# A change to a kernel

A Trainium2 kernel in Tile. Each change is traced through the code before it is run; then its result is given, and at the end why.

## The inputs

From the reference program:

~~~python
D_MODEL = 1024
BATCH = 1
SEQ = 512
DEPTH = 2
N_MIXERS = 3
GRID_W = 64
EPS = 1e-6
N_HEADS = 16
HEAD_DIM = D_MODEL // N_HEADS
N_KV_HEADS = 4
Q_BLOCK = 128
ROPE_THETA = 10000.0
HY_ORDER = 2
HY_EMB_DIM = 33
HY_FILTER_WIDTH = 64
HY_FAST_DECAY = 0.3
HY_SLOW_DECAY = 1.5
HY_TARGET = 1e-2
S5_GROUP = 16
S5_GROUPS = D_MODEL // S5_GROUP
S5_STATE = 64
S5_DT_MIN = 1e-3
S5_DT_MAX = 1e-1
D_FF = 2816
DEPTH_2 = 1
HEAD_DIM_2 = 64
N_HEADS_SWA = D_MODEL // (2 * HEAD_DIM_2)
N_KV_SWA = max(1, N_HEADS_SWA // 4)
N_HEADS_FOX = D_MODEL // (2 * HEAD_DIM_2)
WINDOW = 128
BLOCK = 128
D_FF_2 = ((8 * D_MODEL // 3 + 127) // 128) * 128
CONV_WIDTH = 3
NEG = -1e30
Q_A = N_HEADS_SWA * HEAD_DIM_2
KV_A = N_KV_SWA * HEAD_DIM_2
Q_B = N_HEADS_FOX * HEAD_DIM_2
F_B = N_HEADS_FOX
D_IN = Q_A + 2 * KV_A + 3 * Q_B + F_B
D_MIX = Q_A + Q_B
_drawn_inputs = setup_inputs
def setup_inputs(seed=0):
    out = dict(first_inputs(seed))
    for name, value in second_inputs(seed + 1).items():
        if name != "x":
            out[name + "_2"] = value
    return out
def setup_inputs(seed=0):
    import zlib
    import numpy as np
    out = dict(_drawn_inputs(seed))
    spreads = {}
    factors = {'norm1_g': 4.119,
     'norm2_g': 6.176,
     'final_g': 2.676,
     'attn_q_gain': 8.0,
     'attn_k_gain': 8.0,
     'hy_conv_b': 4.703,
     'hy_f_b1': 4.968,
     'hy_f_b2': 3.024,
     'hy_f_freq': 8.0,
     'ffn_conv_b': 8.0,
     'g_attn_2': 6.253,
     'sinks_2': 198.89,
     'g_mlp_2': 3.548,
     'conv_b_2': 8.0}
    for name, (base, spread) in spreads.items():
        noise = np.random.default_rng([zlib.crc32(name.encode()), seed]).standard_normal(out[name].shape)
        drawn = base * np.exp(spread * noise) if base else spread * noise
        out[name] = __import__('jax').numpy.asarray(drawn.astype(out[name].dtype))
    for name, factor in factors.items():
        out[name] = (out[name] * factor).astype(out[name].dtype)
    return out
~~~

## The kernel

This version passes the check below. Parts that the changes do not touch are left out, as marked.

~~~python
import math
from contextlib import ExitStack
import numpy as np
import concourse.bass as bass
import concourse.tile as tile
from concourse import mybir
F32 = mybir.dt.float32
F32R = mybir.dt.float32r
AF = mybir.ActivationFunctionType
ALU = mybir.AluOpType
AX = mybir.AxisListType.X
P = 128
D = 1024
L = 512
KC = D // P
NF = 22
EPS = 1e-6
NEG = -1e30
HYE = [(0, 0), (1, 0), (0, 1), (1, 1), (2, 0), (0, 2), (1, 2), (2, 1), (0, 3), (1, 3), (2, 2), (2, 3)]
HYB = ["ka", "qa0", "qa1", "v0", "qa2", "v1", "qa3", "kb0", "qb0", "kb1", "qb1", "kb2", "qb2", "kb3", "qb3"]
PSUM = bass.MemoryType.PSUM
HALVES = ((0, 256), (256, 512))
VEC = [
# ... lines 24 to 30 left out
VOFF = {}
# ... lines 32 to 35 left out
NVEC = _o
class Build:
    def __init__(self, ctx, tc, a):
        self.ctx, self.tc, self.nc, self.a = ctx, tc, tc.nc, a
        self.bg = []
        self.later = []
        self.per_tick = 1
        self.fill = []
        self.made = {}
        self.late = None
        self.nt = 3
    def v(self, name, i=0, n=1):
        o, _ = VOFF[name]
        return self.vec[:, o + i : o + i + n]
    def tick(self):
        for _ in range(min(self.per_tick, len(self.bg))):
            self.bg.pop(0)()
    def pump(self, n):
        while n > 0 and self.fill:
            if next(self.fill[0], None) is None:
                self.fill.pop(0)
            else:
                n -= 1
    def need(self, key):
        while key not in self.made:
            self.pump(1)
        return self.made.pop(key)
    def flush(self):
        while self.bg:
            self.bg.pop(0)()
    def split(self, raw, hi, lo, eng=None):
        self.nc.scalar.activation(hi, raw, AF.Copy)
        return (eng or self.nc.vector).tensor_tensor(lo, raw, hi, op=ALU.subtract)
    def raw(self):
        return self.wp.tile([P, 1024], F32, tag="raw", name="raw", bufs=4)
    def stream(self, ap, n):
        parts = {}
        def part(p):
            if p not in parts:
                w = min(8, n - 8 * p) * P
                raw = self.raw()[:, :w]
                self.nc.sync.dma_start(out=raw, in_=ap[:, p * 1024 : p * 1024 + w])
                hi = self.wp.tile([P, 1024], F32R, tag="whi", name="whi", bufs=3)
                lo = self.wp.tile([P, 1024], F32R, tag="wlo", name="wlo", bufs=3)
                last = self.split(raw, hi[:, :w], lo[:, :w])
                parts[p] = (hi, lo)
                with self.tc.issue_after(last.ins):
                    self.tick()
            return parts[p]
        def get(i, m=1):
            hi, lo = part(i // 8)
            o = (i % 8) * P
            return hi[:, o : o + m * P], lo[:, o : o + m * P]
        return get
    def mm3(self, out, lhs, rhs, start, stop):
        mm = self.nc.tensor.matmul
        mm(out, lhs[0], rhs[0], start=start, stop=False)
        mm(out, lhs[0], rhs[1], start=False, stop=False)
        return mm(out, lhs[1], rhs[0], start=False, stop=stop)
    def lin_ps(self, name="lin"):
        return self.psl.tile([P, 512], F32, tag="lin", name=name)
    def psx(self, tag, bufs, dt=F32):
        return self.ps.tile([P, 512], dt, tag=tag, name=tag, bufs=bufs)
    def setup(self):
        nc, tc, ctx = self.nc, self.tc, self.ctx
        self.pp = ctx.enter_context(tc.tile_pool(name="pp", bufs=1))
        self.wp = ctx.enter_context(tc.tile_pool(name="wp", bufs=2))
        self.psl = ctx.enter_context(tc.tile_pool(name="psl", bufs=2, space=PSUM))
        pp = self.pp
        self.vec = pp.tile([P, NVEC], F32, name="vec")
        nc.sync.dma_start(out=self.vec, in_=self.a["vec"])
        self.ident = pp.tile([P, P], F32, name="ident")
        nc.sync.dma_start(out=self.ident, in_=self.a["ident"])
        self.identR = pp.tile([P, P], F32R, name="identR")
        nc.vector.tensor_copy(self.identR, self.ident)
        self.mean1 = pp.tile([P, 1], F32, name="mean1")
        self.ones = pp.tile([P, P], F32, name="ones")
        nc.vector.memset(self.ones, 1.0)
        nc.vector.memset(self.mean1, 1.0 / D)
        self.one = pp.tile([P, 1], F32, name="one")
        nc.vector.memset(self.one, 1.0)
        self.half = pp.tile([P, 16], F32, name="half")
        nc.vector.memset(self.half, -0.5)
        self.x = pp.tile([P, KC, L], F32, name="x")
        self.hh = pp.tile([P, KC, L], F32R, name="hh")
        self.hl = pp.tile([P, KC, L], F32R, name="hl")
        self.mod = [pp.tile([P, 48], F32, name=f"mod{i}") for i in range(3)]
        self.rn = pp.tile([P, 16], F32, name="rn")
        self.G = {}
    def silu_c(self, pool, nm):
        self.cb = pool.tile([P, D], F32, name="cb" + nm)
        self.nc.sync.dma_start(out=self.cb, in_=self.a[nm])
        self.nc.scalar.activation(self.cb, self.cb, AF.Silu)
    def ada_col(self, layer, m, r):
        nc = self.nc
        mod = self.mod[layer]
        nc.vector.scalar_tensor_tensor(
            out=r, in0=r, scalar=1.0, in1=self.cb, op0=ALU.mult, op1=ALU.mult, accum_out=mod[:, m : m + 1]
        )
        if m % 8 == 7:
            nc.vector.tensor_tensor(
                mod[:, m - 7 : m + 1], mod[:, m - 7 : m + 1], self.v(f"ada_b{layer}", m - 7, 8), op=ALU.add
            )
    def ada_tasks(self, layer, js, pool, eng=None, n=1):
        ms = [8 * j + i for j in js for i in range(8)]
        raw = {}
        def step(i):
            if i >= n:
                self.ada_col(layer, ms[i - n], raw.pop(i - n))
            if i < len(ms):
                raw[i] = pool.tile([P, D], F32, tag="araw", name="ada_raw", bufs=n)
                (eng or self.nc.sync).dma_start(out=raw[i], in_=self.a["ada_w"][layer, ms[i]])
        return [lambda i=i: step(i) for i in range(len(ms) + n)]
    def ada_first(self, m):
        r = self.raw()
        self.nc.sync.dma_start(out=r, in_=self.a["ada_w"][0, m])
        self.ada_col(0, m, r)
    def m(self, layer, j, kc):
        return self.mod[layer][:, j * 8 + kc : j * 8 + kc + 1]
    def gain(self, name, layer, j, gname, times=None):
        nc = self.nc
        t = self.pp.tile([P, 8], F32, name="G" + name)
        nc.vector.scalar_tensor_tensor(
            out=t, in0=self.mod[layer][:, j * 8 : j * 8 + 8], scalar=1.0, in1=self.v(gname, 0, 8),
            op0=ALU.add, op1=ALU.mult,
        )
        if times:
            nc.vector.tensor_tensor(t, t, self.v(times, 0, 8), op=ALU.mult)
        return t
    def sq_add(self, pool, m, t0, t1, ss, scale=None, key="ss"):
        nc = self.nc
        xa = self.x[:, m, t0:t1]
        sc = 1.0 if scale is None else scale
        if m == 0:
            nc.scalar.activation(ss[:, t0:t1], xa, AF.Square, scale=sc)
            return
        sq = pool.tile([P, 512], F32, tag="tmp", name="sq", bufs=self.nt)
        nc.scalar.activation(sq[:, : t1 - t0], xa, AF.Square, scale=sc)
        eng = nc.vector if m >= 6 else nc.gpsimd
        eng.tensor_tensor(ss[:, t0:t1], ss[:, t0:t1], sq[:, : t1 - t0], op=ALU.add)
    def rstd(self, ss, t0, second=None):
        nc = self.nc
        if t0 == 0:
            self.R = self.pp.tile([P, L], F32, tag="R", name="R", bufs=1)
        ps = self.lin_ps("ms")
        n = 2 if second is None else 4
        for i in range(n):
            src = ss if i < 2 else second[0]
            o = t0 + (i % 2) * P
            nc.tensor.matmul(ps[:, i : i + 1], src[:, o : o + P], self.mean1, start=True, stop=True)
        r = self.pp.tile([P, 4], F32, tag="r", name="r", bufs=2)
        nc.vector.tensor_scalar(r[:, 0:2], ps[:, 0:2], scalar1=EPS, scalar2=None, op0=ALU.add)
        nc.gpsimd.tensor_tensor(r[:, 0:2], r[:, 0:2], self.half[:, 0:2], op=ALU.pow)
        Rt = self.R[:, t0 : t0 + 256]
        outs = [(0, Rt)]
        if second is not None:
            nc.vector.tensor_tensor(r[:, 2:4], ps[:, 2:4], r[:, 0:2], op=ALU.mult)
            nc.vector.tensor_tensor(r[:, 2:4], r[:, 2:4], r[:, 0:2], op=ALU.mult)
            nc.vector.tensor_scalar(r[:, 2:4], r[:, 2:4], scalar1=EPS, scalar2=None, op0=ALU.add)
            nc.gpsimd.tensor_tensor(r[:, 2:4], r[:, 2:4], self.half[:, 0:2], op=ALU.pow)
            nc.vector.tensor_tensor(r[:, 2:4], r[:, 2:4], r[:, 0:2], op=ALU.mult)
            outs = [(2, Rt), (0, second[1])]
        def spread():
            res = None
            for c, out in outs:
                dg = self.pp.tile([P, 256], F32, tag="dg", name="dg", bufs=1)
                for i in range(2):
                    nc.vector.tensor_scalar(
                        dg[:, i * P : (i + 1) * P], self.ident, scalar1=r[:, c + i : c + i + 1], scalar2=None,
                        op0=ALU.mult,
                    )
                ps = self.lin_ps("rb")
                nc.tensor.matmul(ps[:, :256], self.ones, dg, start=True, stop=True)
                nc.scalar.activation(out, ps[:, :256], AF.Copy)
                res = res or ps
            return res[:, :256] if t0 == 0 else Rt
        return spread
    def make_h(self, r, t0, t1, G, sh):
        nc = self.nc
        for kc in range(KC):
            t = self.pp.tile([P, 256], F32, tag="ht", name="ht", bufs=3)
            xa, hh, hl = self.x[:, kc, t0:t1], self.hh[:, kc, t0:t1], self.hl[:, kc, t0:t1]
            if kc % 2:
                nc.gpsimd.tensor_tensor(t, xa, self.R[:, t0:t1], op=ALU.mult)
                nc.scalar.activation(t, t, AF.Identity, scale=G[:, kc : kc + 1], bias=sh(kc))
                self.split(t, hh, hl)
            else:
                nc.vector.scalar_tensor_tensor(
                    out=t, in0=xa, scalar=G[:, kc : kc + 1], in1=r, op0=ALU.mult, op1=ALU.mult
                )
                nc.scalar.activation(hh, t, AF.Identity, bias=sh(kc))
                nc.vector.scalar_tensor_tensor(
                    out=hl, in0=t, scalar=sh(kc), in1=hh, op0=ALU.add, op1=ALU.subtract
                )
    def h_rhs(self, kc, t0=0, t1=L):
        return self.hh[:, kc, t0:t1], self.hl[:, kc, t0:t1]
    def m_tile(self, get, b0, nk, rhs, ps, t0, t1):
        for k in range(nk):
            last = self.mm3(ps, get(b0 + k), rhs(k, t0, t1), k == 0, k == nk - 1)
        return last
    def out_proj(self, ap, nk, rhs, gcol, after, half):
        with self.tc.tile_pool(name="pso", bufs=5, space=PSUM) as self.ps:
            self._out_proj(ap, nk, rhs, gcol, after, half)
    def _out_proj(self, ap, nk, rhs, gcol, after, half):
        ns = 2 if nk > 8 else 3
        b0 = (KC - ns) * nk
        get = self.stream(ap, KC * nk)
        for m in range(KC - ns):
            ps = self.psx("o", 5)
            self.m_tile(get, m * nk, nk, rhs, ps, 0, L)
            self.resid(m, ps, 0, L, gcol)
            after(m, 0, L)
        self.flush()
        for t0, t1 in HALVES:
            if t0 and nk > 8:
                get, b0 = self.stream(ap[:, b0 * P :], ns * nk), 0
            for i in range(ns):
                m = KC - ns + i
                ps = self.psx("o", 5)
                self.m_tile(get, b0 + i * nk, nk, rhs, ps[:, : t1 - t0], t0, t1)
                self.resid(m, ps, t0, t1, gcol)
                after(m, t0, t1)
            if t0:
                for _ in self.late:
                    pass
            self.late = half(t0, t1)
            if t0 == 0:
                next(self.late)
    def finish(self, ins=None):
        if self.late:
            with self.tc.issue_after(ins.ins) if ins else ExitStack():
                next(self.late, None)
    def resid(self, m, ps, t0, t1, gcol):
        self.nc.vector.scalar_tensor_tensor(
            out=self.x[:, m, t0:t1], in0=ps[:, : t1 - t0], scalar=gcol(m), in1=self.x[:, m, t0:t1],
            op0=ALU.mult, op1=ALU.add,
        )
    def ffn(self, layer, after, half, pools):
        nc, tc = self.nc, self.tc
        a = self.a
        causal = layer == 2
        pool, hp = pools
        ghi = hp.tile([P, NF, L], F32R, name="ghi")
        glo = hp.tile([P, NF, L], F32R, name="glo")
        cur = {}
        def conv(src, t, w, b, nw, c):
            if causal:
                nc.scalar.activation(t, src, AF.Identity, bias=b, scale=w(2))
                for s, k in ((1, 1), (2, 0)):
                    nc.vector.scalar_tensor_tensor(
                        out=t[:, s:], in0=src[:, : L - s], scalar=w(k), in1=t[:, s:], op0=ALU.mult, op1=ALU.add
                    )
            else:
                nc.scalar.activation(t, src, AF.Identity, bias=b, scale=w(1))
                nc.vector.scalar_tensor_tensor(
                    out=t[:, 1:], in0=src[:, : L - 1], scalar=w(0), in1=t[:, 1:], op0=ALU.mult, op1=ALU.add
                )
                nc.vector.scalar_tensor_tensor(
                    out=t[:, : L - 1], in0=src[:, 1:], scalar=w(2), in1=t[:, : L - 1], op0=ALU.mult, op1=ALU.add
                )
        def full(tile_i, ps):
            i, which = divmod(tile_i, 2)
            cur[which] = ps
            if which == 0:
                return
            t = pool.tile([P, L], F32, tag="tmp", name="ft", bufs=self.nt)
            if causal:
                va = pool.tile([P, L], F32, tag="tmp", name="fva", bufs=self.nt)
                conv(cur[0], va, lambda k: self.v("cw2", k * 44 + i), self.v("cb2", i), 44, i)
                conv(cur[1], t, lambda k: self.v("cw2", k * 44 + 22 + i), self.v("cb2", 22 + i), 44, i)
                val = va
            else:
                conv(cur[0], t, lambda k: self.v(f"fcw{layer}", k * 22 + i), self.v(f"fcb{layer}", i), 22, i)
                val = cur[1]
            nc.scalar.activation(t, t, AF.Silu)
            nc.vector.tensor_tensor(t, val, t, op=ALU.mult)
            self.split(t, ghi[:, i], glo[:, i])
        get = self.stream(a[f"wup{layer}"], 2 * NF * KC)
        with tc.tile_pool(name="psf", bufs=6, space=PSUM) as self.ps:
            for i in range(NF):
                pss = [self.psx("ff", 6), self.psx("ff", 6)]
                for t0, t1 in HALVES if i == 0 else ((0, L),):
                    for j in range(2):
                        ins = self.m_tile(get, (2 * i + j) * KC, KC, self.h_rhs, pss[j][:, t0:t1], t0, t1)
                        self.finish(ins)
                for j in range(2):
                    full(2 * i + j, pss[j])
        self.out_proj(
            a[f"wdn{layer}"], NF, lambda k, t0, t1: (ghi[:, k, t0:t1], glo[:, k, t0:t1]),
            lambda m: self.m(layer, 5, m), after, half,
        )
    def dft_mat(self, name, pool):
        n = self.a[name].shape[1]
        hi = pool.tile([P, n // 256, 256], F32R, name=name + "h")
        lo = pool.tile([P, n // 256, 256], F32R, name=name + "l")
        for i in range(n // 1024):
            raw = self.raw()
            self.nc.sync.dma_start(out=raw, in_=self.a[name][:, 1024 * i : 1024 * (i + 1)])
            sl = slice(4 * i, 4 * i + 4)
            self.split(raw.rearrange("p (a b) -> p a b", b=256), hi[:, sl], lo[:, sl])
        return hi, lo
    def sines(self, pool, ps, b, out):
        nc = self.nc
        arg = pool.tile([P, L], F32, tag="tmp", name="arg", bufs=self.nt)[:64]
        n = pool.tile([P, L], F32, tag="tmp", name="argn", bufs=self.nt)[:64]
# ... lines 341 to 354 left out
    def hyena_filter(self, between):
        nc, tc, a = self.nc, self.tc, self.a
        with ExitStack() as c:
            pool = c.enter_context(tc.tile_pool(name="filt", bufs=1))
            self.ps = c.enter_context(tc.tile_pool(name="psfi", bufs=1, space=PSUM))
            zT = pool.tile([P, L], F32, tag="tmp", name="zT", bufs=self.nt)[:33]
            nc.sync.dma_start(out=zT, in_=a["zT"])
            w1 = pool.tile([33, 64], F32, name="w1")
            nc.sync.dma_start(out=w1, in_=a["f_w1"])
            w2 = pool.tile([64, 64], F32, name="w2")
            nc.sync.dma_start(out=w2, in_=a["f_w2"])
            dec, raw3 = {}, {}
            def load(blk):
                cg = blk // 2
                if cg not in dec:
                    dec[cg] = pool.tile([P, 4, 256], F32, tag="dec", name="dec", bufs=2)
                    nc.sync.dma_start(out=dec[cg], in_=a["decay"][cg])
                raw3[blk] = pool.tile([P, 512], F32, tag="w3r", name="w3r", bufs=2)
                nc.sync.dma_start(out=raw3[blk], in_=a["w3"][blk])
            load(0)
            C = self.dft_mat("dftC", pool)
# ... lines 376 to 379 left out
            a1 = pool.tile([P, L], F32, tag="tmp", name="a1", bufs=self.nt)[:64]
# ... lines 381 to 383 left out
            a2 = pool.tile([P, L], F32, tag="tmp", name="a2", bufs=self.nt)[:64]
            self.sines(pool, ps[:64], b2, a2)
            st = pool.tile([P, L], F32R, name="st")
            nc.scalar.activation(st[:64], a2, AF.Copy)
            nc.vector.tensor_tensor(st[64:], a2, st[:64], op=ALU.subtract)
            for cg in range(4):
                for o in range(2):
# ... lines 391 to 394 left out
                    wsd = pool.tile([P, 512], F32, tag="w3s", name="w3s", bufs=1)
                    nc.gpsimd.tensor_tensor(wsd[:, :256], raw[:, :256], raw[:, 256:], op=ALU.add)
                    nc.gpsimd.tensor_tensor(wsd[:, 256:], raw[:, :256], raw[:, 256:], op=ALU.subtract)
                    wh = pool.tile([P, 512], F32R, tag="w3h", name="w3h", bufs=2)
                    wl = pool.tile([P, 512], F32R, tag="w3l", name="w3l", bufs=2)
                    self.split(wsd, wh, wl)
                    eh = pool.tile([P, 4, 2, 256], F32R, tag="eh", name="eh", bufs=2)
                    el = pool.tile([P, 4, 2, 256], F32R, tag="el", name="el", bufs=2)
                    acc = pool.tile([P, 4, 256], F32, tag="kacc", name="kacc", bufs=1)
                    for tt in range(4):
# ... lines 405 to 409 left out
                        eo = pool.tile([P, 2, 256], F32, tag="eo", name="eo", bufs=3)
# ... lines 411 to 414 left out
                        if tt == 0:
                            r0 = pool.tile([1, 256], F32, tag="row0", name="row0", bufs=1)
# ... lines 417 to 421 left out
                        ab = pool.tile([P, 2, 256], F32, tag="ab", name="ab", bufs=2)
# ... lines 423 to 436 left out
                    for ft in range(2):
                        sd = pool.tile([P, 2, 512], F32, tag="ksd", name="ksd", bufs=2)
# ... lines 439 to 444 left out
    def spectrum(self, pool, C, ft, src, sd):
# ... lines 446 to 459 left out
        ev = pool.tile([P, 512], F32, tag="tmp", name="ev", bufs=self.nt)
# ... lines 461 to 464 left out
    def token_major(self, get, b0, evac):
        for tt in range(4):
            ps = self.lin_ps()
            for kc in range(KC):
                ins = self.mm3(
                    ps[:, :256], self.h_rhs(kc, tt * P, (tt + 1) * P), get(b0 + 2 * kc, 2), kc == 0, kc == KC - 1
                )
                if kc == KC - 1:
                    evac(tt, ps)
                    self.finish(ins)
                yield 1
    def att_psum(self, c):
        self.ps = c.enter_context(self.tc.tile_pool(name="psatt", bufs=1, space=PSUM))
    def pt_tiles(self, pool):
        return tuple(
            pool.tile([P, 4, 256], F32R, tag="PT" + x, name="PT" + x, bufs=2) for x in "hl"
        )
    def norm_probs(self, pr, sm, n):
        self.nc.gpsimd.tensor_tensor(pr, pr, sm.broadcast_to([P, n]), op=ALU.mult)
    def pv_out(self, ps, head, dst):
        nc = self.nc
        t = self.pp.tile([P, L], F32, tag="R", name="ot", bufs=1)[:64]
        nc.scalar.activation(t, ps[64:], AF.Copy)
        r = 64 * (head % 2)
        self.last = nc.vector.tensor_tensor(dst[r : r + 64, head // 2], ps[:64], t, op=ALU.add)
    def attention(self, after, half):
        nc, tc, a = self.nc, self.tc, self.a
        with ExitStack() as c:
            pool = c.enter_context(tc.tile_pool(name="attn", bufs=1))
            c2 = c.enter_context(ExitStack())
            self.att_psum(c2)
            self.bg += self.ada_tasks(0, (2, 3, 4), pool)
            AB = {}
            tb = pool.tile([P, 512], F32, tag="tmp", name="rope", bufs=self.nt)
# ... lines 499 to 501 left out
            for nm, sc in (("k", 1.0), ("q", 0.125)):
# ... lines 503 to 507 left out
                t = pool.tile([P, 2, 4, 64], F32, tag=tag, name="AB" + nm, bufs=n)
                A, B = t[:, 0], t[:, 1]
                def gb(lo):
                    return g[:, lo : lo + 32].unsqueeze(1).broadcast_to([P, 4, 32])
# ... lines 512 to 518 left out
            KH = pool.tile([P, 4, L], F32R, name="KH")
            KL = pool.tile([P, 4, L], F32R, name="KL")
            V2 = pool.tile([P, 4, 4, 128], F32R, name="V2")
            of = pool.tile([P, KC, L], F32, name="of")
            get = self.stream(a["wqkv"], 6 * 16)
            def rows(i):
                qs = pool.tile([P, 4, 4, 64], F32, tag="qs", name="qs", bufs=2)
                def evac(tt, ps):
                    nc.scalar.activation(qs[:, tt].rearrange("p h d -> p (h d)"), ps[:, :256], AF.Copy)
                yield from self.token_major(get, (0, 16, 48, 64, 80)[i], evac)
                return qs
            def roped(qs, kind):
                t1 = pool.tile([P, 4, 4, 64], F32, tag="qt1", name="qt1", bufs=1)
                q16 = qs.rearrange("p t h d -> p (t h) d")
                nc.scalar.activation(t1, qs, AF.Square)
                ss = pool.tile([P, 16], F32, tag="qss", name="qss", bufs=2)
                y = pool.tile([P, 16], F32, tag="qy", name="qy", bufs=2)
# ... lines 536 to 539 left out
                A, B = AB[kind]
                def bc(t, lo, hi):
                    return t[:, :, lo:hi].unsqueeze(2).broadcast_to([P, 4, 4, hi - lo])
                nc.vector.tensor_tensor(t1, qs, bc(A, 0, 64), op=ALU.mult)
                for lo in (0, 32):
                    t2 = pool.tile([P, L], F32, tag="qt2", name="qt2", bufs=1)
# ... lines 546 to 550 left out
            def heads_first(src, h):
                pt = self.psx("pt", 3, F32R)
                for tt in range(4):
                    nc.tensor.transpose(
                        pt[:, tt * P : (tt + 1) * P], src[:, tt, h].rearrange("p a d -> p (a d)"), self.identR
                    )
                return pt
            def run(gen):
                while True:
                    try:
                        next(gen)
                    except StopIteration as e:
                        return e.value
            def halves(t1):
                q2 = pool.tile([P, 4, 4, 2, 64], F32R, tag="q2", name="q2", bufs=1)
                nc.scalar.activation(q2[:, :, :, 0], t1, AF.Copy)
                nc.vector.tensor_tensor(q2[:, :, :, 1], t1, q2[:, :, :, 0], op=ALU.subtract)
                return q2
            def queries_T(q2, h):
                t = pool.tile([P, L], F32R, tag="qT", name="qT", bufs=4)
                nc.scalar.activation(t, heads_first(q2, h), AF.Copy)
                return t
            def evac_v(tt, ps):
                pv = ps[:, :256].rearrange("p (h d) -> p h d", h=4)
                nc.scalar.activation(V2[:, tt, :, :64], pv, AF.Copy)
                nc.vector.tensor_tensor(V2[:, tt, :, 64:], pv, V2[:, tt, :, :64], op=ALU.subtract)
            def run(gen):
                while True:
                    try:
                        next(gen)
                    except StopIteration as e:
                        return e.value
# ... lines 583 to 599 left out
                def more(gen):
                    for _ in range(2):
                        next(gen)
# ... lines 603 to 630 left out
            for kc in range(KC):
                self.split(of[:, kc], self.hh[:, kc], self.hl[:, kc], nc.vector if kc > 5 else nc.gpsimd)
            c2.close()
            self.out_proj(a["wo"], KC, self.h_rhs, lambda m: self.m(0, 2, m), after(pool), half(pool))
    def head(self, pool, h, qT, KH, KL, V, of):
        nc = self.nc
        pv = self.psx("pv", 1)
        for b in range(2):
            PTh, PTl = self.pt_tiles(pool)
            for i in range(2):
                qt = 2 * b + i
                sc = self.psx("sc", 2)
                q = qT[:, qt * P : (qt + 1) * P]
                nc.tensor.matmul(sc, q, KH, start=True, stop=False)
                nc.tensor.matmul(sc, q, KL, start=False, stop=True)
                nm = pool.tile([P, 1], F32, tag="nm", name="nm", bufs=4)
                sm = pool.tile([P, 1], F32, tag="sm", name="sm", bufs=4)
                nc.vector.tensor_reduce(out=nm, in_=sc, op=ALU.max, axis=AX, negate=True)
                pr = pool.tile([P, L], F32, tag="tmp", name="pr", bufs=self.nt)
                nc.scalar.activation(pr, sc, AF.Exp, bias=nm, accum_out=sm)
                nc.vector.reciprocal(sm, sm)
                self.norm_probs(pr, sm, L)
                pt = self.psx("pt", 3)
                for kt in range(4):
                    nc.tensor.transpose(pt[:, kt * P : (kt + 1) * P], pr[:, kt * P : (kt + 1) * P], self.ident)
                ptv = pt.rearrange("p (k q) -> p k q", k=4)
                self.split(ptv, PTh[:, :, i * P : (i + 1) * P], PTl[:, :, i * P : (i + 1) * P])
                if i == 0:
                    yield 1
            o = pv[:, b * 256 : (b + 1) * 256]
            for kt in range(4):
                nc.tensor.matmul(o, V(kt), PTh[:, kt], start=kt == 0, stop=False)
                nc.tensor.matmul(o, V(kt), PTl[:, kt], start=False, stop=kt == 3)
            yield 1
        self.pv_out(pv, h, of)
    def hyena(self, after, half):
        nc, tc, a = self.nc, self.tc, self.a
        with ExitStack() as c:
            pool = c.enter_context(tc.tile_pool(name="hy", bufs=1))
            c2 = c.enter_context(ExitStack())
            self.ps = c2.enter_context(tc.tile_pool(name="pshy", bufs=1, space=PSUM))
            zf = pool.tile([P, KC, L], F32, name="zf")
            get = self.stream(a["hwin"], 24 * KC)
            n = [0]
            def branch(part, cg):
                if part == 0:
                    dst = zf[:, 2 * cg : 2 * cg + 2]
                else:
                    dst = pool.tile([P, 2, L], F32, tag="xg", name="xg", bufs=3)
                pss = [self.lin_ps(), self.lin_ps()]
                for t0, t1 in HALVES if n[0] == 0 else ((0, L),):
                    for j in range(2):
                        ins = self.m_tile(get, (n[0] + j) * KC, KC, self.h_rhs, pss[j][:, t0:t1], t0, t1)
                        self.finish(ins)
                n[0] += 2
# ... lines 686 to 700 left out
            C = self.dft_mat("dftC", pool)
# ... lines 702 to 722 left out
    def long_conv(self, pool, C, Ge, z, cg, o, gate):
        nc = self.nc
        blk = cg * 2 + o
        zTh = pool.tile([P, 4, 256], F32R, tag="zTh", name="zTh", bufs=1)
        zTl = pool.tile([P, 4, 256], F32R, tag="zTl", name="zTl", bufs=1)
# ... lines 728 to 737 left out
        for ft in range(2):
            K = pool.tile([P, 2, 2, 256], F32, tag="K", name="K", bufs=2)
            nc.sync.dma_start(out=K.rearrange("p a b c -> p (a b c)"), in_=self.kspec[blk, ft])
            def t512(nm):
                return pool.tile([P, 2, 256], F32, tag="cv", name=nm, bufs=8)
# ... lines 743 to 752 left out
            PMh = pool.tile([P, 2, 512], F32R, tag="PMh", name="PMh", bufs=2)
            PMl = pool.tile([P, 2, 512], F32R, tag="PMl", name="PMl", bufs=2)
# ... lines 755 to 779 left out
    def hybrid(self, after, half):
        nc, tc, a = self.nc, self.tc, self.a
        with ExitStack() as c:
            pool = c.enter_context(tc.tile_pool(name="hyb", bufs=1))
            c2 = c.enter_context(ExitStack())
            self.att_psum(c2)
            bfs = pool.tile([P, 16], F32, name="bfs")
            nc.sync.dma_start(out=bfs, in_=a["bfs"])
            V2 = pool.tile([P, 4, 10, 128], F32R, name="V2")
            of = pool.tile([P, KC, L], F32, name="of")
            ls = pool.tile([P, 4, 8], F32, name="ls")
            get = self.stream(a["whyb"], 48 + 13 * KC)
            def ev(h0, n, c0):
                def evac(tt, ps):
                    pv = ps[:, c0 : c0 + n * 64].rearrange("p (h d) -> p h d", h=n)
                    nc.scalar.activation(V2[:, tt, h0 : h0 + n, :64], pv, AF.Copy)
                    nc.vector.tensor_tensor(
                        V2[:, tt, h0 : h0 + n, 64:], pv, V2[:, tt, h0 : h0 + n, :64], op=ALU.subtract
                    )
                return evac
            def ev_last(tt, ps):
                ev(8, 2, 120)(tt, ps)
                nc.vector.tensor_tensor(ls[:, tt], ps[:, 248:256], bfs[:, :8], op=ALU.add)
# ... lines 803 to 808 left out
            sT = pool.tile([P, 384], F32R, name="sT")
            fT = pool.tile([P, 384], F32R, name="fT")
            nc.vector.tensor_copy(sT, cst[:, :384])
            nc.vector.tensor_copy(fT, cst[:, 384:768])
            sel = pool.tile([40, 8], F32, name="sel")
            nc.vector.tensor_tensor(sel, self.ident[:40, 0:8], self.ident[:40, 32:40], op=ALU.add)
            t = pool.tile([P, 4, 8], F32, name="lst")
# ... lines 816 to 819 left out
            Fq = pool.tile([P, 4, 8], F32, name="Fq")
# ... lines 821 to 829 left out
            FK = pool.tile([40, L], F32R, name="FK")
# ... lines 831 to 835 left out
            def q_stack(ps):
                out = []
                for j in range(2):
                    t = pool.tile([P, L], F32R, tag="qT", name="qT", bufs=6)
                    s = ps[64 * j : 64 * j + 64]
                    nc.scalar.activation(t[:64], s, AF.Copy, scale=0.125)
                    nc.vector.scalar_tensor_tensor(
                        out=t[64:], in0=s, scalar=0.125, in1=t[:64], op0=ALU.mult, op1=ALU.subtract
                    )
                    out.append(t)
                return out
            def k_stack(ps, tag):
                out = []
                for j in range(2):
                    bufs = 4 if tag == "kb" else 2
                    h = pool.tile([P, L], F32R, tag="H" + tag, name="KH", bufs=bufs)
                    lo = pool.tile([P, L], F32R, tag="L" + tag, name="KL", bufs=bufs)
# ... lines 853 to 859 left out
            def proj(nm):
                b0 = seq.index(nm)
                ps = self.lin_ps()
                for k in range(KC):
                    self.mm3(ps, get(starts[b0] + k), self.h_rhs(k, 0, L), k == 0, k == KC - 1)
                    if k == KC - 1:
                        self.made[nm] = k_stack(ps, nm[:2]) if nm[0] == "k" else q_stack(ps)
                    yield 1
            def values(i):
                yield from self.token_major(get, starts[seq.index(f"v{i}")], ev(i * 4, 4, 0))
                self.made[f"v{i}"] = True
# ... lines 871 to 896 left out
    def swa_head(self, pool, h, qT, K, V2, sT, bfs, of):
        nc = self.nc
        KH, KL = K
        kv = 8 + h // 4
        sink = bfs[:, 8 + h : 9 + h]
        slope = pool.tile([P, P], F32R, tag="slope", name="slope", bufs=1)
        nc.scalar.activation(slope, self.ident, AF.Copy, scale=2.0 ** -(h + 1))
        nm = pool.tile([P, 4], F32, tag="nm4", name="nm4", bufs=2)
        sm = pool.tile([P, 4], F32, tag="sm4", name="sm4", bufs=2)
        es = pool.tile([P, 4], F32, tag="es4", name="es4", bufs=2)
        po = self.psx("pv", 1)
        for b in range(2):
# ... lines 909 to 928 left out
            pr = pool.tile([P, L], F32, tag="tmp", name="pr", bufs=self.nt)
# ... lines 930 to 962 left out
    def fox_head(self, pool, h, qT, K, V2, fT, sel, FK, Fq, of):
        nc = self.nc
        KH, KL = K
        po = self.psx("pv", 1)
        row = pool.tile([40, 128], F32R, tag="selh", name="selh", bufs=2)
        nc.gpsimd.tensor_copy(row, sel[:, h : h + 1].broadcast_to([40, 128]))
        for b in range(2):
# ... lines 970 to 973 left out
            for i in range(2):
# ... lines 975 to 983 left out
                nb = pool.tile([P, 1], F32, tag="nm", name="nm", bufs=4)
                sm = pool.tile([P, 1], F32, tag="sm", name="sm", bufs=4)
# ... lines 986 to 989 left out
                pr = pool.tile([P, L], F32, tag="tmp", name="pr", bufs=self.nt)
# ... lines 991 to 1009 left out
    def run(self):
        nc, tc, a, ctx = self.nc, self.tc, self.a, self.ctx
        self.setup()
        self.kspec = nc.dram_tensor("kspec", [8, 2, P, 1024], F32).ap()
        ss = self.pp.tile([P, L], F32, name="ss")
        def between(i, pool):
# ... lines 1016 to 1024 left out
            if i >= 6:
                t0, t1 = HALVES[i - 6]
                r = self.rstd(ss, t0)()
                self.make_h(r, t0, t1, self.G["n1_0"], lambda k: self.m(0, 0, k))
        cp = ctx.enter_context(ExitStack())
        self.silu_c(cp.enter_context(tc.tile_pool(name="cp", bufs=1)), "c")
        self.hyena_filter(between)
        def after(pool):
            return lambda m, t0, t1: self.sq_add(pool, m, t0, t1, ss)
        def to_h(key, layer, j, gname):
            def half(pool):
                def go(t0, t1):
                    if t0 == 0:
                        self.G[key] = self.gain(key, layer, j + 1, gname)
                    spread = self.rstd(ss, t0)
                    def steps():
                        r = spread()
                        yield 1
                        self.make_h(r, t0, t1, self.G[key], lambda k: self.m(layer, j, k))
                    return steps()
                return go
            return half
        self.nt = 4
        self.attention(after, to_h("n2_0", 0, 3, "n2g0"))
        with ExitStack() as c:
            pool = c.enter_context(tc.tile_pool(name="f0", bufs=1))
            hp = c.enter_context(tc.tile_pool(name="f0h", bufs=1))
# ... lines 1052 to 1059 left out
        with ExitStack() as c:
            pool = c.enter_context(tc.tile_pool(name="f1", bufs=1))
            hp = c.enter_context(tc.tile_pool(name="f1h", bufs=1))
# ... lines 1063 to 1065 left out
            s2 = pool.tile([P, L], F32, name="s2")
            def after1(m, t0, t1):
                self.sq_add(pool, m, t0, t1, ss)
                self.sq_add(pool, m, t0, t1, s2, scale=self.v("fg", m))
            def half1(t0, t1):
                if t0 == 0:
                    self.G["n1_2"] = self.gain("n1_2", 2, 1, "gattn", times="fg")
                spread = self.rstd(ss, t0, second=(s2, ss[:, t0:t1]))
                def steps():
                    r = spread()
                    yield 1
                    self.make_h(r, t0, t1, self.G["n1_2"], lambda k: self.m(2, 0, k))
                return steps()
            self.ffn(1, after1, half1, (pool, hp))
        def scale_x(kc):
            nc.vector.scalar_tensor_tensor(
                out=self.x[:, kc], in0=self.x[:, kc], scalar=self.v("fg", kc), in1=ss, op0=ALU.mult, op1=ALU.mult
            )
        self.nt = 4
        self.later = [lambda kc=kc: scale_x(kc) for kc in range(KC)]
        self.hybrid(after, to_h("n2_2", 2, 3, "gmlp"))
        def half2(t0, t1):
            spread = self.rstd(ss, t0)
            def steps():
                r = spread()
                yield 1
                for kc in range(KC):
                    nc.vector.scalar_tensor_tensor(
                        out=self.x[:, kc, t0:t1], in0=self.x[:, kc, t0:t1], scalar=self.v("gfin", kc),
                        in1=r, op0=ALU.mult, op1=ALU.mult,
                    )
                    nc.sync.dma_start(out=a["out"][:, kc, t0:t1], in_=self.x[:, kc, t0:t1])
            return steps()
        with ExitStack() as c:
            pool = c.enter_context(tc.tile_pool(name="f2", bufs=1))
            hp = c.enter_context(tc.tile_pool(name="f2h", bufs=1))
            self.ffn(2, after(pool), half2, (pool, hp))
            self.finish()
            self.finish()
def _dft():
    f = np.arange(256) + 0.5
    C = np.zeros((128, 8, 256), np.float32)
    G = np.zeros((128, 8, 256), np.float32)
    for q in range(2):
        t = 2 * np.arange(256) + q
        ang = 2 * np.pi * np.outer(t, f) / 1024
        cs, sn = np.cos(ang), -np.sin(ang)
        for h in range(2):
            for part, mat in ((0, cs), (1, sn)):
                C[:, (q * 2 + h) * 2 + part] = mat[h * 128 : (h + 1) * 128]
                G[:, (q * 2 + h) * 2 + part] = mat.T[h * 128 : (h + 1) * 128]
    return C.reshape(128, 2048), G[:, :4].reshape(128, 1024)
def _constants():
# ... lines 1119 to 1139 left out
    C, G = _dft()
# ... lines 1141 to 1157 left out
def _blocks(w, cols=P):
    K, M = w.shape
    return w.reshape(K // P, P, M // cols, cols).transpose(1, 2, 0, 3).reshape(P, -1)
def _vec(inp):
    def fm(a):
        return np.asarray(a).reshape(-1, P).T
    def c64(a):
        o = np.zeros((P, 1), np.float32)
        o[:64, 0] = np.asarray(a).reshape(-1)
        return o
# ... lines 1168 to 1221 left out
def kernel(**inputs):
# ... lines 1223 to 1226 left out
    aps = {
        k: nc.dram_tensor(k, v.shape, mybir.dt.from_np(v.dtype), kind="ExternalInput").ap() for k, v in arrays.items()
    }
    aps["out"] = nc.dram_tensor("out", (P, KC, L), F32, kind="ExternalOutput").ap()
# ... lines 1231 to 1236 left out
~~~

## The check

Each version is built for the chip and then run in the instruction-level simulator with its race detector on. The run must end, and the outputs must be finite and agree with the reference within bounds. A version can fail by a data race, a semaphore race, a deadlock, NaN or inf, wrong values, a read of memory that it has not written, or a refusal by the build. The simulator fills memory that was never written with NaN and refuses most reads of bytes that still belong to an earlier tile. Tile gives a tile its slot at its first write; tiles of one tag take their slots in the order in which the code first writes them, while other ready work may be reordered; a deadlock over slots is found when the kernel is built. The race detector takes semaphore waits and drains, with what follows from them, as order. Queue order serves between TensorE's matmuls and transposes, except in the row-tile case below; on another engine it does not order a compute instruction's write after an earlier compute instruction's read, whatever the distance. It also counts as data races, when nothing orders them, two engines on one PSUM bank and 32-partition quadrant, reads included; two matmuls from different row tiles of one tiling mode into one bank and quadrant; and two Pool instructions in which different Q7 cores both read or both write the same 16 partitions, the cores being counted from each operand's start partition. A wait on an engine's compute instruction covers its earlier compute instructions. Most reads of SBUF or PSUM bytes last written under another tensor's name are refused, padding included.

## Change 1, to the kernel above

~~~diff
--- before.py
+++ after.py
@@ -91,7 +91,7 @@
         mm = self.nc.tensor.matmul
         mm(out, lhs[0], rhs[0], start=start, stop=False)
         mm(out, lhs[0], rhs[1], start=False, stop=False)
-        return mm(out, lhs[1], rhs[0], start=False, stop=stop)
+        mm(out, lhs[1], rhs[0], start=False, stop=stop)
     def lin_ps(self, name="lin"):
         return self.psl.tile([P, 512], F32, tag="lin", name=name)
     def psx(self, tag, bufs, dt=F32):
@@ -136,14 +136,14 @@
             nc.vector.tensor_tensor(
                 mod[:, m - 7 : m + 1], mod[:, m - 7 : m + 1], self.v(f"ada_b{layer}", m - 7, 8), op=ALU.add
             )
-    def ada_tasks(self, layer, js, pool, eng=None, n=1):
+    def ada_tasks(self, layer, js, pool, eng=None, n=1, tag="araw"):
         ms = [8 * j + i for j in js for i in range(8)]
         raw = {}
         def step(i):
             if i >= n:
                 self.ada_col(layer, ms[i - n], raw.pop(i - n))
             if i < len(ms):
-                raw[i] = pool.tile([P, D], F32, tag="araw", name="ada_raw", bufs=n)
+                raw[i] = pool.tile([P, D], F32, tag=tag, name="ada_raw", bufs=n)
                 (eng or self.nc.sync).dma_start(out=raw[i], in_=self.a["ada_w"][layer, ms[i]])
         return [lambda i=i: step(i) for i in range(len(ms) + n)]
     def ada_first(self, m):
@@ -188,6 +188,7 @@
         nc.gpsimd.tensor_tensor(r[:, 0:2], r[:, 0:2], self.half[:, 0:2], op=ALU.pow)
         Rt = self.R[:, t0 : t0 + 256]
         outs = [(0, Rt)]
+        res = None
         if second is not None:
             nc.vector.tensor_tensor(r[:, 2:4], ps[:, 2:4], r[:, 0:2], op=ALU.mult)
             nc.vector.tensor_tensor(r[:, 2:4], r[:, 2:4], r[:, 0:2], op=ALU.mult)
@@ -195,21 +196,17 @@
             nc.gpsimd.tensor_tensor(r[:, 2:4], r[:, 2:4], self.half[:, 0:2], op=ALU.pow)
             nc.vector.tensor_tensor(r[:, 2:4], r[:, 2:4], r[:, 0:2], op=ALU.mult)
             outs = [(2, Rt), (0, second[1])]
-        def spread():
-            res = None
-            for c, out in outs:
-                dg = self.pp.tile([P, 256], F32, tag="dg", name="dg", bufs=1)
-                for i in range(2):
-                    nc.vector.tensor_scalar(
-                        dg[:, i * P : (i + 1) * P], self.ident, scalar1=r[:, c + i : c + i + 1], scalar2=None,
-                        op0=ALU.mult,
-                    )
-                ps = self.lin_ps("rb")
-                nc.tensor.matmul(ps[:, :256], self.ones, dg, start=True, stop=True)
-                nc.scalar.activation(out, ps[:, :256], AF.Copy)
-                res = res or ps
-            return res[:, :256] if t0 == 0 else Rt
-        return spread
+        for c, out in outs:
+            dg = self.pp.tile([P, 256], F32, tag="dg", name="dg", bufs=1)
+            for i in range(2):
+                nc.vector.tensor_scalar(
+                    dg[:, i * P : (i + 1) * P], self.ident, scalar1=r[:, c + i : c + i + 1], scalar2=None, op0=ALU.mult
+                )
+            ps = self.lin_ps("rb")
+            nc.tensor.matmul(ps[:, :256], self.ones, dg, start=True, stop=True)
+            nc.scalar.activation(out, ps[:, :256], AF.Copy)
+            res = res or ps
+        return res[:, :256] if t0 == 0 else Rt
     def make_h(self, r, t0, t1, G, sh):
         nc = self.nc
         for kc in range(KC):
@@ -231,40 +228,34 @@
         return self.hh[:, kc, t0:t1], self.hl[:, kc, t0:t1]
     def m_tile(self, get, b0, nk, rhs, ps, t0, t1):
         for k in range(nk):
-            last = self.mm3(ps, get(b0 + k), rhs(k, t0, t1), k == 0, k == nk - 1)
-        return last
+            self.mm3(ps, get(b0 + k), rhs(k, t0, t1), k == 0, k == nk - 1)
     def out_proj(self, ap, nk, rhs, gcol, after, half):
+        get = self.stream(ap, KC * nk)
         with self.tc.tile_pool(name="pso", bufs=5, space=PSUM) as self.ps:
-            self._out_proj(ap, nk, rhs, gcol, after, half)
-    def _out_proj(self, ap, nk, rhs, gcol, after, half):
-        ns = 2 if nk > 8 else 3
-        b0 = (KC - ns) * nk
-        get = self.stream(ap, KC * nk)
+            self._out_proj(get, nk, rhs, gcol, after, half)
+    def _out_proj(self, get, nk, rhs, gcol, after, half):
+        ns = 1 if nk > 8 else 3
         for m in range(KC - ns):
             ps = self.psx("o", 5)
             self.m_tile(get, m * nk, nk, rhs, ps, 0, L)
             self.resid(m, ps, 0, L, gcol)
             after(m, 0, L)
         self.flush()
+        make = []
         for t0, t1 in HALVES:
-            if t0 and nk > 8:
-                get, b0 = self.stream(ap[:, b0 * P :], ns * nk), 0
-            for i in range(ns):
-                m = KC - ns + i
+            for m in range(KC - ns, KC):
                 ps = self.psx("o", 5)
-                self.m_tile(get, b0 + i * nk, nk, rhs, ps[:, : t1 - t0], t0, t1)
+                self.m_tile(get, m * nk, nk, rhs, ps[:, : t1 - t0], t0, t1)
                 self.resid(m, ps, t0, t1, gcol)
                 after(m, t0, t1)
-            if t0:
-                for _ in self.late:
-                    pass
-            self.late = half(t0, t1)
-            if t0 == 0:
-                next(self.late)
-    def finish(self, ins=None):
+            if make:
+                make.pop()()
+            make.append(half(t0, t1))
+        self.late = make.pop()
+    def finish(self):
         if self.late:
-            with self.tc.issue_after(ins.ins) if ins else ExitStack():
-                next(self.late, None)
+            f, self.late = self.late, None
+            f()
     def resid(self, m, ps, t0, t1, gcol):
         self.nc.vector.scalar_tensor_tensor(
             out=self.x[:, m, t0:t1], in0=ps[:, : t1 - t0], scalar=gcol(m), in1=self.x[:, m, t0:t1],
@@ -316,8 +307,8 @@
                 pss = [self.psx("ff", 6), self.psx("ff", 6)]
                 for t0, t1 in HALVES if i == 0 else ((0, L),):
                     for j in range(2):
-                        ins = self.m_tile(get, (2 * i + j) * KC, KC, self.h_rhs, pss[j][:, t0:t1], t0, t1)
-                        self.finish(ins)
+                        self.m_tile(get, (2 * i + j) * KC, KC, self.h_rhs, pss[j][:, t0:t1], t0, t1)
+                    self.finish()
                 for j in range(2):
                     full(2 * i + j, pss[j])
         self.out_proj(
@@ -466,12 +457,13 @@
         for tt in range(4):
             ps = self.lin_ps()
             for kc in range(KC):
-                ins = self.mm3(
+                self.mm3(
                     ps[:, :256], self.h_rhs(kc, tt * P, (tt + 1) * P), get(b0 + 2 * kc, 2), kc == 0, kc == KC - 1
                 )
                 if kc == KC - 1:
                     evac(tt, ps)
-                    self.finish(ins)
+                    if tt == 1:
+                        self.finish()
                 yield 1
     def att_psum(self, c):
         self.ps = c.enter_context(self.tc.tile_pool(name="psatt", bufs=1, space=PSUM))
@@ -493,7 +485,7 @@
             pool = c.enter_context(tc.tile_pool(name="attn", bufs=1))
             c2 = c.enter_context(ExitStack())
             self.att_psum(c2)
-            self.bg += self.ada_tasks(0, (2, 3, 4), pool)
+            self.bg += self.ada_tasks(0, (2,), pool)
             AB = {}
             tb = pool.tile([P, 512], F32, tag="tmp", name="rope", bufs=self.nt)
             cosd, sind = (tb[:, o : o + 128].rearrange("p (t d) -> p t d", t=4) for o in (0, 128))
@@ -631,6 +623,9 @@
             for kc in range(KC):
                 self.split(of[:, kc], self.hh[:, kc], self.hl[:, kc], nc.vector if kc > 5 else nc.gpsimd)
             c2.close()
+            self.flush()
+            self.bg += self.ada_tasks(0, (3, 4), pool, nc.gpsimd, 2, "qs")
+            self.per_tick = 3
             self.out_proj(a["wo"], KC, self.h_rhs, lambda m: self.m(0, 2, m), after(pool), half(pool))
     def head(self, pool, h, qT, KH, KL, V, of):
         nc = self.nc
@@ -680,8 +675,8 @@
                 pss = [self.lin_ps(), self.lin_ps()]
                 for t0, t1 in HALVES if n[0] == 0 else ((0, L),):
                     for j in range(2):
-                        ins = self.m_tile(get, (n[0] + j) * KC, KC, self.h_rhs, pss[j][:, t0:t1], t0, t1)
-                        self.finish(ins)
+                        self.m_tile(get, (n[0] + j) * KC, KC, self.h_rhs, pss[j][:, t0:t1], t0, t1)
+                    self.finish()
                 n[0] += 2
                 for j in range(2):
                     ch = part * 8 + 2 * cg + j
@@ -1024,7 +1019,7 @@
                     self.sq_add(pool, m, 0, L, ss)
             if i >= 6:
                 t0, t1 = HALVES[i - 6]
-                r = self.rstd(ss, t0)()
+                r = self.rstd(ss, t0)
                 self.make_h(r, t0, t1, self.G["n1_0"], lambda k: self.m(0, 0, k))
         cp = ctx.enter_context(ExitStack())
         self.silu_c(cp.enter_context(tc.tile_pool(name="cp", bufs=1)), "c")
@@ -1036,12 +1031,8 @@
                 def go(t0, t1):
                     if t0 == 0:
                         self.G[key] = self.gain(key, layer, j + 1, gname)
-                    spread = self.rstd(ss, t0)
-                    def steps():
-                        r = spread()
-                        yield 1
-                        self.make_h(r, t0, t1, self.G[key], lambda k: self.m(layer, j, k))
-                    return steps()
+                    r = self.rstd(ss, t0)
+                    return lambda: self.make_h(r, t0, t1, self.G[key], lambda k: self.m(layer, j, k))
                 return go
             return half
         self.nt = 4
@@ -1070,12 +1061,8 @@
             def half1(t0, t1):
                 if t0 == 0:
                     self.G["n1_2"] = self.gain("n1_2", 2, 1, "gattn", times="fg")
-                spread = self.rstd(ss, t0, second=(s2, ss[:, t0:t1]))
-                def steps():
-                    r = spread()
-                    yield 1
-                    self.make_h(r, t0, t1, self.G["n1_2"], lambda k: self.m(2, 0, k))
-                return steps()
+                r = self.rstd(ss, t0, second=(s2, ss[:, t0:t1]))
+                return lambda: self.make_h(r, t0, t1, self.G["n1_2"], lambda k: self.m(2, 0, k))
             self.ffn(1, after1, half1, (pool, hp))
         def scale_x(kc):
             nc.vector.scalar_tensor_tensor(
@@ -1085,22 +1072,19 @@
         self.later = [lambda kc=kc: scale_x(kc) for kc in range(KC)]
         self.hybrid(after, to_h("n2_2", 2, 3, "gmlp"))
         def half2(t0, t1):
-            spread = self.rstd(ss, t0)
-            def steps():
-                r = spread()
-                yield 1
+            r = self.rstd(ss, t0)
+            def go():
                 for kc in range(KC):
                     nc.vector.scalar_tensor_tensor(
                         out=self.x[:, kc, t0:t1], in0=self.x[:, kc, t0:t1], scalar=self.v("gfin", kc),
                         in1=r, op0=ALU.mult, op1=ALU.mult,
                     )
                     nc.sync.dma_start(out=a["out"][:, kc, t0:t1], in_=self.x[:, kc, t0:t1])
-            return steps()
+            return go
         with ExitStack() as c:
             pool = c.enter_context(tc.tile_pool(name="f2", bufs=1))
             hp = c.enter_context(tc.tile_pool(name="f2h", bufs=1))
             self.ffn(2, after(pool), half2, (pool, hp))
-            self.finish()
             self.finish()
 def _dft():
     f = np.arange(256) + 0.5
~~~

### Trace

1. Inventory, in diff order.
   - `mm3` and `m_tile` lose their return value.
   - `ada_tasks` gets a `tag` argument.
   - `rstd` runs the spread inline (`dg`, `lin` PSUM, `R`, and also `ss` with `second`) and returns `res[:, :256]` or `Rt`.
   - `out_proj` makes the stream once. `_out_proj` takes `ns` 2 to 1 for nk 22, with no second stream, and a `make` list replaces generators.
   - `finish` takes no argument and calls a function once.
   - `ffn` and `branch` call `finish` once per half; `token_major` calls it at tt == 1.
   - `attention` queues group 2 first, then groups 3 and 4 on tag "qs" by gpsimd DMA, with `per_tick = 3`.
   - `between`, `to_h`, `half1` and `half2` follow the new protocol, and one final `finish()` is removed.

2. Are any removed return values still used? The printed users, `ffn`, `token_major` and `branch`, all drop `ins`. `stream` uses `last` from `split`, which still returns the tensor_tensor. The hyena filter path now takes `r = self.rstd(ss, t0)` without the extra call. Callers inside the left-out parts of attention, hyena and hybrid cannot be checked.

3. Weights in `_out_proj` with nk = 22. `ns = 1`, so m = 0..6 run full width; m = 6 takes blocks 132..153, parts 16..19. m = 7 takes blocks 154..175, parts 19, 20, 21. Half 1 asks for blocks 154..175 again and `parts` returns the cached tiles. "whi" and "wlo" have 3 buffers. Part 21 replaces 18, so 19, 20 and 21 hold the three slots. Would anything allocate a fourth between the halves? `half` and `make_h` allocate `dg`, `r`, `ht`, `R`, `lin` and the tile of `gain`, no "whi" or "wlo", and no tick occurs because no new part is loaded. The three stay valid.

4. nk = 8: `ns = 3`, m = 5, 6, 7 use parts 5, 6, 7, which again makes three tiles for three slots. First halves read columns 0:256, second halves 256:512.

5. Does the moved `make_h` overwrite `hh` too early? In attention's projection the rhs is `h_rhs`, hence `hh` and `hl` themselves. Trace: half 0 matmuls read 0:256; `half(0,256)` runs `rstd` and writes no `hh`; half 1 matmuls read 256:512; `make.pop()()` writes `hh[:, :, 0:256]`; `half(256,512)` runs `rstd`; `late` holds the second `make_h`. Every earlier reader is traced before the writer, so the tracked write-after-read dependencies cover it. Nothing reads the old values afterwards.

6. PSUM slots of tag "lin", 2 buffers. Half 0 without `second`: "ms" in slot 0, "rb" in slot 1, returned as `res[:, :256]`. Half 1 matmuls use tag "o", so "rb" survives. `make_h` reads it, and only then does half 1's `rstd` write another "ms" and "rb". With `second`: ms slot 0, rb(2) slot 1, rb(0) slot 0 after the ms reads finish. `res` is the first rb, slot 1, untouched until `make_h`. Half 1 returns `Rt`, in SBUF, so a late call holds no bank. Banks: 2 lin plus 5 "o" is 7 of 8; in `ffn` 2 plus 6 is 8, unchanged.

7. Could `branch` deadlock, since `pss` holds both lin slots when `finish` is called? The deferred function is only `make_h`, with "ht" tiles and no `lin_ps`. The second half's matmuls continue in the slots already held. No cycle arises.

8. Order of late h against its readers. `ffn`, i = 0: the 0:256 matmuls for j = 0, 1 run, `finish()` writes 256:512, then the 256:512 matmuls run. `token_major`: tt = 0 and 1 read tokens 0..255, `finish` comes at tt == 1 after `evac`, and tt = 2 reads 256 onward. In hybrid the first consumer is in left-out lines; the 48 leading value blocks in `whyb` fit a token-major start, and `proj` called `finish` in neither version. The old protocol needed two calls, at tt 0 and 1, with h complete at the same tt 1.

9. `R`, bufs=1, shared with "ot" in `pv_out`. The late `make_h` reads `self.R` at tt == 1 of the first values, before a head is finished, and the next `self.R` is made at the next t0 == 0. The allocation therefore still follows all reads.

10. `ss` with `second`. Half 0 writes `ss[:, 0:256]` after its ms matmuls; half 1's `sq_add` touches only 256:512. Half 1 now writes `ss[:, 256:512]` immediately, after its own ms matmuls. `make_h` reads R and x, not ss. `scale_x` reads `ss` and changes x, so it must follow the late `make_h`; where `later` is drained is left out, but late h still completes at tt 1 as before.

11. Modulation tasks. Group 2: 8 + 1 = 9 steps; `wqkv` has 96 blocks, 12 parts, 12 ticks, and then `self.flush()` completes it before `resid` reads `m(0, 2, m)`. Groups 3 and 4: 16 columns, n = 2, 18 steps. Parts 0..4 give 5 ticks of 3, 15 steps, and `self.flush()` runs 3 more before `gain` reads group 4. Step 0 fills raw 0, step 1 raw 1, step 2 consumes raw 0 and then takes its slot; step 17 consumes the last. Column m % 8 == 7 adds the bias after all eight columns.

12. Tag "qs": [P,4,4,64] F32 is 4096 bytes, [P,D] F32 is 4096 bytes, both bufs=2. The pool does not grow. The DMA writes all 1024 elements before `ada_col` reads them, so no old name is read. Old `qs` readers were traced before and the slot release waits for them. A gpsimd DMA of F32 to F32 needs no cast and is legal; the Trainium skill's DMA page puts plain DMAs issued from GpSimd on the software generator, and Tile supplies the full completion wait.

13. Can `issue_after` close a cycle with three tasks per tick? The edge goes from DVE `ada_col` instructions back to the already traced `lo` subtraction. `ada_col` waits on a DMA traced in an earlier step; that DMA waits for an `ada_col` two steps earlier. Pool's `sq_add` sits in the same traced order. Every edge points backward.

14. `per_tick` stays 3 afterwards unless left-out lines reset it. Larger ticks only advance tasks, each of which still consumes before it reallocates. `self.cb` is needed by groups 3 and 4 within attention; `cp` is closed, if at all, in unprinted lines after attention returns.

15. Final output. Half 0's `go` runs inside `_out_proj` after half 1's matmuls and stores 0:256. Half 1's `go` is `late`, and the single remaining `self.finish()` stores 256:512. Its closures bind their own `t0`, `t1`, `r`. Both halves of `out` are written once.

16. Weighing. No printed line gives a fault. The riskiest new access is the pair of "qs" slots refilled by Pool DMAs, closed by equal size, the tracked slot release and `raw.pop(i - n)` before each new tile. Next is the cached reuse of parts 19, 20, 21, closed by bufs=3. Remaining risk lies in left-out callers. The forecast is a pass.

Verdict before the run: it passes the check (chance of passing: 90 in 100).

### Result

The version passed the check.

## Why change 1 passed

A near version deadlocked:

~~~text
DeadlockException: Deadlock detected!
Tile K_7671 (needed by I-7672, InstDMACopy from kernel.py::747) is waiting for a slot of tag 'K' (without tag= or offset=, a tile's tag is its name) of pool 'hy' (bufs=2); all of that tag's slots are held by K_7487, K_7567.
Tile whi_7292 (needed by I-7294, InstActivation from kernel.py::67) is waiting for a slot of tag 'whi' (without tag= or offset=, a tile's tag is its name) of pool 'wp' (bufs=3); all of that tag's slots are held by whi_7087, whi_7123, whi_7262.
Tile rb_7154 (needed by I-7155, InstMatmult from kernel.py::208) is waiting for a slot of tag 'lin' of pool 'psl' (bufs=2); all of that tag's slots are held by lin_7083, lin_7084.
[cut]
~~~

From that version to this one (the hunks that bear on the fault; 14 others are left out):

~~~diff
--- before.py
+++ after.py
@@ -196,19 +197,15 @@
             nc.vector.tensor_tensor(r[:, 2:4], r[:, 2:4], r[:, 0:2], op=ALU.mult)
             outs = [(2, Rt), (0, second[1])]
-        def spread():
-            res = None
-            for c, out in outs:
-                dg = self.pp.tile([P, 256], F32, tag="dg", name="dg", bufs=1)
-                for i in range(2):
-                    nc.vector.tensor_scalar(
-                        dg[:, i * P : (i + 1) * P], self.ident, scalar1=r[:, c + i : c + i + 1], scalar2=None,
-                        op0=ALU.mult,
-                    )
-                ps = self.lin_ps("rb")
-                nc.tensor.matmul(ps[:, :256], self.ones, dg, start=True, stop=True)
-                nc.scalar.activation(out, ps[:, :256], AF.Copy)
-                res = res or ps
-            return res[:, :256] if t0 == 0 else Rt
-        return spread
+        for c, out in outs:
+            dg = self.pp.tile([P, 256], F32, tag="dg", name="dg", bufs=1)
+            for i in range(2):
+                nc.vector.tensor_scalar(
+                    dg[:, i * P : (i + 1) * P], self.ident, scalar1=r[:, c + i : c + i + 1], scalar2=None, op0=ALU.mult
+                )
+            ps = self.lin_ps("rb")
+            nc.tensor.matmul(ps[:, :256], self.ones, dg, start=True, stop=True)
+            nc.scalar.activation(out, ps[:, :256], AF.Copy)
+            res = res or ps
+        return res[:, :256] if t0 == 0 else Rt
     def make_h(self, r, t0, t1, G, sh):
         nc = self.nc
@@ -247,25 +242,19 @@
             after(m, 0, L)
         self.flush()
+        make = []
         for t0, t1 in HALVES:
-            if t0 and nk > 8:
-                get, b0 = self.stream(ap[:, b0 * P :], ns * nk), 0
-            for i in range(ns):
-                m = KC - ns + i
+            for m in range(KC - ns, KC):
                 ps = self.psx("o", 5)
-                self.m_tile(get, b0 + i * nk, nk, rhs, ps[:, : t1 - t0], t0, t1)
+                self.m_tile(get, m * nk, nk, rhs, ps[:, : t1 - t0], t0, t1)
                 self.resid(m, ps, t0, t1, gcol)
                 after(m, t0, t1)
-            if t0:
-                self.finish_all()
-            self.late = half(t0, t1)
-            if t0 == 0:
-                next(self.late)
-                next(self.late)
-    def finish(self, ins):
-        with self.tc.issue_after(ins.ins):
-            next(self.late, None)
-    def finish_all(self):
-        for _ in self.late:
-            pass
+            if make:
+                make.pop()()
+            make.append(half(t0, t1))
+        self.late = make.pop()
+    def finish(self):
+        if self.late:
+            f, self.late = self.late, None
+            f()
     def resid(self, m, ps, t0, t1, gcol):
         self.nc.vector.scalar_tensor_tensor(
@@ -687,7 +676,6 @@
                 for t0, t1 in HALVES if n[0] == 0 else ((0, L),):
                     for j in range(2):
-                        ins = self.m_tile(get, (n[0] + j) * KC, KC, self.h_rhs, pss[j][:, t0:t1], t0, t1)
-                        self.finish(ins)
-                    self.finish_all()
+                        self.m_tile(get, (n[0] + j) * KC, KC, self.h_rhs, pss[j][:, t0:t1], t0, t1)
+                    self.finish()
                 n[0] += 2
                 for j in range(2):
@@ -1044,11 +1032,6 @@
                     if t0 == 0:
                         self.G[key] = self.gain(key, layer, j + 1, gname)
-                    def steps():
-                        spread = self.rstd(ss, t0)
-                        yield 1
-                        r = spread()
-                        yield 1
-                        self.make_h(r, t0, t1, self.G[key], lambda k: self.m(layer, j, k))
-                    return steps()
+                    r = self.rstd(ss, t0)
+                    return lambda: self.make_h(r, t0, t1, self.G[key], lambda k: self.m(layer, j, k))
                 return go
             return half
~~~

The risky place is `branch`. It takes `pss = [self.lin_ps(), self.lin_ps()]`, both slots of "lin" (bufs=2), and calls `finish` between the 0:256 and 256:512 matmuls. The latter need the second half of h, so work deferred to that point must not want a "lin" slot.

Here `half(t0, t1)` runs all of `rstd`, both "ms" and "rb", inside `_out_proj`, before `pss` is first written. What is left for `finish` is only `make_h`, with "ht" tiles and, for t0 = 256, `Rt` in SBUF.

The near version deferred `rstd` and `spread` into `steps()`. For the second half, the first `finish(ins)` after j = 0 ran `rstd`, while one slot was still unused. The second, after j = 1, ran `spread`, whose "rb" wanted a third. The message shows it: `rb_7154` waits for 'lin', held by `lin_7083, lin_7084`. These two are very likely `pss`. They are held until their readers after the 256:512 matmuls are done, and those matmuls need the h that `rb` feeds. The K and whi waits likely follow from it.

The kernel before the change also deferred `spread`, but ran it at the first `finish`, after j = 0, before the second tile's first write. The rule comes from the message and the slot behaviour: a slot goes at first write and stays until its tile's last use, read or write.

On a chip. No chip run of this version is shown, and a pass in the simulator leaves that open.

The trace in hindsight. The forecast was right. Step 7 decided it: "The deferred function is only `make_h`, with "ht" tiles and no `lin_ps`"; step 6 supplies the other half, that half 1 returns `Rt`.

Step 8 is false in "the 48 leading value blocks in `whyb`": `HYB` places "v0" and "v1" after "ka" and two or more query stacks, so at most one 16-block unit can lead; 48 is 3 × 16 in total.

Steps 2, 8, 10 and 14 rested partly on left-out lines: unseen callers, the order in hybrid, the draining of `later`, and any reset of `per_tick`. The pass settles these for the simulator. The reuse of parts 19, 20, 21 and of the two "qs" slots, recounted, holds.

To carry over. When work is moved across a point where a consumer already holds every PSUM slot of a tag, list the tiles that the deferred part itself allocates, and count the slots at each deferred call, not only once per loop.
